# A change to a kernel

A Trainium2 kernel in raw Bass. Each change is traced through the code before it is run; then its result is given, and at the end why.

## The inputs

From the reference program:

~~~python
D_MODEL = 1024
BATCH = 1
SEQ = 512
DEPTH = 1
F32 = jnp.float32
CHUNK = 64
N_BRANCH = 4
BRANCH_WIDTH = D_MODEL
EPS = 1e-6
SSM_HEAD_DIM = 64
SSM_HEADS = BRANCH_WIDTH // SSM_HEAD_DIM
SSM_GROUPS = 4
SSM_STATE = 128
SSM_CONV = 4
SSM_XBC = BRANCH_WIDTH + 2 * SSM_GROUPS * SSM_STATE
LRU_BLOCKS = 16
LRU_BLOCK = BRANCH_WIDTH // LRU_BLOCKS
LRU_CONV = 4
LRU_C = 8.0
RET_HEADS = 8
RET_QK_DIM = 64
RET_V_DIM = BRANCH_WIDTH // RET_HEADS
RET_QK = RET_HEADS * RET_QK_DIM
ROPE_BASE = 10000.0
RWKV_HEAD = 64
RWKV_HEADS = BRANCH_WIDTH // RWKV_HEAD
RWKV_W_LORA = 64
RWKV_A_LORA = 64
RWKV_G_LORA = 128
RWKV_IN = 3 * BRANCH_WIDTH + RWKV_W_LORA + RWKV_A_LORA + RWKV_G_LORA
RWKV_LN_EPS = 64e-5
D_FF = 256 * ((8 * D_MODEL // 3 + 255) // 256)
FFN_CONV = 3
IN_SPLITS = (BRANCH_WIDTH, SSM_XBC, SSM_HEADS,
             BRANCH_WIDTH, BRANCH_WIDTH,
             RET_QK, RET_QK, BRANCH_WIDTH, BRANCH_WIDTH,
             RWKV_IN,
             N_BRANCH * D_MODEL)
def setup_inputs(seed=0):
    out = dict(first_inputs(seed))
    for name, value in second_inputs(seed + 1).items():
        if name != "x":
            out[name + "_2"] = value
    return out
def setup_inputs(seed=0):
    import zlib
    import numpy as np
    out = dict(_drawn_inputs(seed))
    spreads = {}
    factors = {'c_2': 8.0,
     'ctx_2': 8.0,
     'c_ctx_2': 8.0,
     'w_mod_2': 8.0,
     'b_mod_2': 8.0,
     'norm_mix_2': 8.0,
     'norm_ffn_2': 8.0,
     'w_in_2': 8.0,
     'conv_qkv_2': 8.0,
     'a_log_2': 8.0,
     'dt_bias_2': 8.0,
     'gdn_norm_2': 8.0,
     'na_rpb_2': 8.0,
     'w_out_2': 8.0,
     'w_router_2': 8.0,
     'w_gate_2': 8.0,
     'w_up_2': 8.0,
     'w_down_2': 8.0}
    for name, (base, spread) in spreads.items():
        noise = np.random.default_rng([zlib.crc32(name.encode()), seed]).standard_normal(out[name].shape)
        drawn = base * np.exp(spread * noise) if base else spread * noise
        out[name] = __import__('jax').numpy.asarray(drawn.astype(out[name].dtype))
    for name, factor in factors.items():
        out[name] = (out[name] * factor).astype(out[name].dtype)
    return out
~~~

## The kernel

This version passes the check below. Parts that the changes do not touch are left out, as marked.

~~~python
from contextlib import ExitStack
import numpy as np
import concourse.bass as bass
from concourse import mybir
F32 = mybir.dt.float32
ALU = mybir.AluOpType
ACT = mybir.ActivationFunctionType
AX = mybir.AxisListType
P = 128
D = 1024
KT = D // P
T = 512
TT = T // P
# ... lines 14 to 20 left out
H_PL = 0
MRG_PL = 8
RING_PL = 16
RING = 6
WORK = RING_PL + 2 * RING
# ... lines 26 to 96 left out
    both = lambda m: np.concatenate([m[:64, :64], m[:64, :64]], axis=0).astype(np.float32)
# ... lines 98 to 107 left out
def ret_tables():
    lg = np.log1p(-np.exp2(-5.0 - np.arange(8)))
# ... lines 110 to 112 left out
    m = np.exp(lg[:, None, None] * np.abs(l - s)[None]) * seen[None]
# ... lines 114 to 121 left out
        self.sem, self.n = sem, 0
# ... lines 123 to 126 left out
class Core:
    def __init__(self, nc, ctx, dram):
# ... lines 129 to 135 left out
        self.ps = ctx.enter_context(nc.psum_tensor("ps", [P, 8, 512], F32))
        self.loaded = [self.sem(f"loaded{i}") for i in range(RING)]
        self.piece_done = self.sem("piece_done")
        self.pieces = 0
        self.ahead = 0
        self.plan, self.planned = [], 0
# ... lines 142 to 157 left out
    def sb(self, name, n):
        return self.ctx.enter_context(self.nc.sbuf_tensor(name, [P, n], F32))
    def sem(self, name):
        s = (self.phases or self.ctx).enter_context(self.nc.semaphore(name))
        if self.phases:
            self.used.append(s)
        return s
# ... lines 165 to 167 left out
    def clear_retired(self, pool):
# ... lines 169 to 172 left out
    def pl(self, i, n=1):
        return self.arena[:, i * T:(i + n) * T]
# ... lines 175 to 180 left out
    def bank(self, b):
        return self.ps[:, b, :]
def load_phase(k, moves, done=None):
    done = done or k.sem(f"moved{k.nc.next_id()}")
    with k.nc.Block() as block:
        @block.sync
        def _(sp):
            for dst, src in moves:
                sp.dma_start(dst, src).then_inc(done, 16)
            sp.wait_ge(done, 16 * len(moves))
def plan(k, step, *args, ring=False, **more):
    k.plan.append((step, args, more, ring))
def run_plan(k):
    for n, (step, args, more, _) in enumerate(k.plan):
        if step is project_phase or step is down_phase or step is experts_phase or step is rwkv_core_phase or "fills" in more:
            following = []
            for later, a, extra, ring in k.plan[n + 1:]:
                if ring:
                    break
                if later is project_phase:
                    following = [p[0] for j in a[1] for p in j["pieces"]][:RING]
                    break
                if later is down_phase:
                    following = down_pieces(a[1])[:RING]
                    break
                if "fills" in extra:
                    following = [f[0] for f in extra["fills"]][:RING]
                    break
                if later is experts_phase:
                    following = [expert_source(k, *piece) for piece in expert_order()[:RING]]
                    break
            more = dict(more, following=following)
        step(*args, **more)
    k.plan.clear()
def load_following(k, sp, following):
    for i, src in enumerate(following):
# ... lines 217 to 220 left out
class Fill:
    def __init__(self, k, fills, banks, tag):
        self.k, self.fills, self.banks = k, fills, banks
        self.piece0, self.ahead = k.pieces, k.ahead
# ... lines 225 to 227 left out
    def sync(self, sp, following, between=None):
        k = self.k
        for i, (src, _, _) in enumerate(self.fills):
# ... lines 231 to 238 left out
        load_following(k, sp, following)
# ... lines 240 to 254 left out
    def evict(self, act, i, func):
        k = self.k
        act.wait_ge(k.piece_done, self.piece0 + i + 1)
        k.nc.scalar.activation(self.fills[i][2], k.bank(self.banks[i % len(self.banks)]), func).then_inc(self.out, 1)
def job(pieces, rhs, eng, dst, m=P, n=T, **more):
# ... lines 260 to 266 stand in the diff
    piece0, a0, d0, c0, q0 = k.pieces, k.n_act, k.n_dve, k.n_conv, k.n_post
    last_piece, evac, na, nd, nconv, npost, np_ = [], [], 0, 0, 0, 0, 0
    for j in jobs:
        np_ += len(j["pieces"])
        last_piece.append(piece0 + np_)
        if j["eng"] == "A":
            na += 1
            evac.append((k.act_evac, a0 + na))
        else:
            nd += 1
            evac.append((k.dve_evac, d0 + nd))
# ... lines 278 to 291 left out
    moved = k.sem(f"moved{k.nc.next_id()}") if moves else None
    if ahead is not None:
        ahead.begin()
    if side is not None:
        side.begin(jobs, moved, 16 * len(moves))
    def slot(g):
        return k.pl(RING_PL + 2 * (g % RING), 2)
    with nc.Block() as block:
        @block.sync
        def _(sp):
            if ahead is not None:
                ahead.sync(sp)
            for i, (src, _, kn) in enumerate(pieces):
                g = piece0 + i
                if i == RING:
                    if ahead is not None:
                        ahead.sync_later(sp)
                    for dst, other in moves:
                        sp.dma_start(dst, other).then_inc(moved, 16)
                if i < k.ahead:
                    continue
                if g >= RING:
                    sp.wait_ge(k.piece_done, g - RING + 1)
                sp.dma_start(slot(g)[:, :src.shape[-1]], src).then_inc(k.loaded[g % RING], 16)
            if len(pieces) <= RING:
# ... lines 317 to 322 stand in the diff
            block.gpsimd(beside)
        @block.tensor
        def _(pe):
            g = piece0
            if ahead is not None:
                ahead.pe(pe)
            for i, j in enumerate(jobs):
                if side is not None:
                    side.pe(pe, i)
# ... lines 332 to 362 left out
                if tail is not None and i >= 1:
                    tail.add(pe, i - 1)
            if tail is not None:
                tail.add(pe, len(jobs) - 1)
        @block.scalar
        def _(act):
            if ahead is not None:
                ahead.act(act)
            for i, j in enumerate(jobs):
                if j.get("raw") is not None:
                    nc.scalar.activation(j["raw"], j["raw"], ACT.Sigmoid).then_inc(k.post_done, 1)
                if j["eng"] == "A":
# ... lines 375 to 378 left out
                    for lo, hi, func in j.get("parts", [(0, j["m"], j.get("func", ACT.Copy))]):
                        s, o = (src, j["dst"]) if hi - lo == P or j.get("swap") else (src[lo:hi, :], j["dst"][lo:hi, :])
# ... lines 381 to 388 left out
                elif j.get("post"):
                    act.wait_ge(k.conv_done, j["conv_n"])
                    ps = j["post"]
                    for n, (lo, hi, func) in enumerate(ps):
                        ins = nc.scalar.activation(j["dst"][lo:hi, :], j["dst"][lo:hi, :], func)
                    ins.then_inc(k.post_done, 1)
                elif tail is not None:
                    act.wait_ge(*evac[i])
                    tail.square(act, i)
                if side is not None:
                    side.act(act, i)
        @block.vector
        def _(dve):
            link = lambda ins: k.dve_chain(dve, ins)
            def take(i, j):
# ... lines 404 to 423 left out
                elif j.get("gate") is not None:
                    if j.get("needs_n"):
                        dve.wait_ge(k.post_done, j["needs_n"])
                    if j["first"]:
# ... lines 428 to 441 left out
            for i, j in enumerate(jobs):
                if j["eng"] == "D":
                    take(i, j)
                if side is not None:
                    side.dve(dve, i)
    k.pieces += np_
    k.ahead = len(following)
# ... lines 449 to 454 left out
def down_phase(k, jobs, planes, turned, sums, copies, following=(), beside=None, tail=None):
# ... lines 456 to 458 left out
    first = [p[1] for p in jobs[0]["pieces"]]
# ... lines 460 to 489 left out
    def x(p, i, n):
        v = k.pl(planes + first[p] + counts[p] * i, counts[p]).rearrange("p (q t) -> p q t", t=T)
# ... lines 492 to 498 left out
        bank, h = (6, u % 2) if n == "P4" else (3 * (u % 2) + i // 2, i % 2)
# ... lines 500 to 504 left out
    with nc.Block() as block:
        @block.sync
        def _(sp):
            for i, src in enumerate(pieces):
# ... lines 509 to 514 left out
            load_following(k, sp, following)
        if beside is not None:
            block.gpsimd(beside)
        @block.tensor
        def _(pe):
# ... lines 520 to 525 left out
            for s in range(STEPS):
# ... lines 527 to 547 left out
                if tail is not None and u >= 1 and p == 0:
                    tail.add(pe, 2 * u - 2)
                    tail.add(pe, 2 * u - 1)
            if tail is not None:
                tail.add(pe, 2 * PAIRS_ - 2)
                tail.add(pe, 2 * PAIRS_ - 1)
        @block.scalar
        def _(act):
            for u in range(PAIRS_):
# ... lines 557 to 559 left out
                nc.scalar.activation(c1, half(u, "P1"), ACT.Copy).then_inc(copied, 1)
                if tail is not None:
                    for c in (2 * u, 2 * u + 1):
                        act.wait_ge(*evac(c))
                        tail.square(act, c)
# ... lines 565 to 634 left out
    k.ahead = len(following)
# ... lines 636 to 648 left out
def fast_phase(k, jobs, h, following=(), beside=None, moves=(), ahead=None, afterwards=None, tail=None, side=None):
# ... lines 650 to 655 left out
    moved = k.sem(f"moved{k.nc.next_id()}") if moves else None
# ... lines 657 to 663 left out
    for i, j in enumerate(jobs):
# ... lines 665 to 678 left out
    if side is not None:
        side.begin(jobs, moved, 16 * len(moves))
    free = [(b, None) for b in range(6)]
    units = []
    for u in h.units:
        if u[0] == "S":
# ... lines 685 to 687 left out
            units.append(dict(kind="S", s=ns, i=i, set=n, banks=dict(P1=at[0], P5=at[1], P7=at[2], P6=at[3], P2=at[0], P3=at[1], P4=at[2])))
            free += [(b, (k.st_asm, asm0 + 5 * ns + 1)), (c, (k.st_asm, asm0 + 5 * ns + 4)), (a, jobs[i]["evac"]), (d, jobs[i + 1]["evac"])]
            ns += 1
        else:
            _, i = u
            at = free.pop(0)
            units.append(dict(kind="C", i=i, bank=at))
            free.append((at[0], jobs[i]["evac"]))
# ... lines 696 to 721 left out
        before = splits[u["s"] - 1] if u["s"] else None
# ... lines 723 to 746 left out
    with nc.Block() as block:
        @block.sync
        def _(sp):
            if ahead is not None:
                ahead.sync(sp)
            for i, (src, _, kn) in enumerate(pieces):
                g = piece0 + i
                if i == RING:
                    if ahead is not None:
                        ahead.sync_later(sp)
                    for dst, other in moves:
# ... lines 758 to 763 left out
            if len(pieces) <= RING:
                for dst, other in moves:
                    sp.dma_start(dst, other).then_inc(moved, 16)
            load_following(k, sp, following)
            if moves:
                sp.wait_ge(moved, 16 * len(moves))
        @block.gpsimd
        def _(pool):
            if beside is not None:
                beside(pool)
# ... lines 774 to 779 left out
            if afterwards is not None:
                afterwards(pool)
        @block.tensor
        def _(pe):
            def halved(u, n, lhs, rhs, first=True):
                b = u["banks"][n][0]
                for q in range(4):
                    last = nc.tensor.matmul(k.bank(b)[:, 0:HT], lhs[:, q * P:(q + 1) * P], rhs[:, q, :], start=(first and q == 0), stop=(q == 3),
# ... lines 788 to 795 left out
            for ui, u in enumerate(units):
                i = u["i"]
                for n, (at, source, _) in enumerate(h.folds):
# ... lines 799 to 808 left out
                if tail is not None and ui >= 2:
# ... lines 810 to 863 left out
                halved(u, "P2", part(u, 0, 1), h.x(st, 1, 0), first=False).then_inc(k.st_mul, 1)
                pe.wait_ge(*put_together(u, "C22"))
                pe.wait_ge(*summed(u, "S4"))
                halved(u, "P3", plane(u, "S4"), h.x(st, 1, 1), first=False).then_inc(k.piece_done, 1)
                pe.wait_ge(*turned(u, "T4"))
                weights_in(pe, u, 1)
                halved(u, "P4", part(u, 1, 1), h.t(st, 3), first=False).then_inc(k.piece_done, 1)
# ... lines 871 to 874 left out
        def _(act):
# ... lines 876 to 911 left out
            for ui, u in enumerate(units):
                for n, (at, source, dst) in enumerate(h.folds):
                    if at == ui:
                        act.wait_ge(k.folded, n + 1)
                        tiles_ = jobs[source]["n"] // P
                        nc.scalar.activation(dst, k.bank(6)[:, 0:16 * tiles_].rearrange("p (t m) -> p t m", m=16), ACT.Copy).then_inc(k.fold_out, 1)
                js = jobs[u["i"]:u["i"] + (2 if u["kind"] == "S" else 1)]
                sigmoids(js)
                if u["kind"] == "S":
# ... lines 921 to 923 left out
                    nc.scalar.activation(h.c1, k.bank(u["banks"]["P1"][0])[:, 0:HT], ACT.Copy).then_inc(k.st_cop, 1)
# ... lines 925 to 1078 left out
    k.ahead = len(following)
# ... lines 1080 to 1089 left out
    def __init__(self, k, src, dst, weight, scratch, bank=7, n=T, shift=None, early=False, squares=KT):
        self.k, self.src, self.dst, self.weight, self.shift, self.n, self.early = k, src, dst, weight, shift, n, early
# ... lines 1092 to 1127 left out
        ins = self.k.nc.tensor.matmul(self.sums, self.k.const("ones"), self.sq(c), start=(c == 0), stop=(c == KT - 1), skip_group_check=True)
# ... lines 1129 to 1142 left out
class HeadNorm:
    def __init__(self, k, planes, gates, weight, scratch):
        self.k, self.planes, self.gates, self.weight = k, planes, gates, weight
# ... lines 1146 to 1179 left out
    def dve(self, dve):
        k, nc = self.k, self.k.nc
        for c in range(4):
# ... lines 1183 to 1186 left out
            nc.vector.scalar_tensor_tensor(out=x, in0=x, scalar=self.weight, in1=self.gates[c], op0=ALU.mult, op1=ALU.mult).then_inc(self.ready, 1)
# ... lines 1188 to 1224 left out
class TwoNorms:
    def __init__(self, k, last, first, acc, turned, weights, ffn_weight):
        self.k, self.last, self.first, self.acc, self.turned, self.weights, self.ffn_weight = k, last, first, acc, turned, weights, ffn_weight
        first.src_in = lambda eng, c: eng.wait_ge(*last.ready_at(c))
# ... lines 1229 to 1236 left out
    def act(self, act):
        act.wait_ge(self.mods_ok, 1)
        self.k.nc.scalar.activation(self.turned, self.k.bank(6), ACT.Copy).then_inc(self.mods_copied, 1)
# ... lines 1240 to 1269 left out
        ins = k.nc.tensor.matmul(out[32 * g:32 * g + 32, :], wide[:, 3 - row:35 - row], k.pl(acc + n), start=(row == 0), stop=(row == 3),
                                 skip_group_check=True)
# ... lines 1272 to 1298 left out
def mamba_phase(k, z, xs, bt, ct, w, fills=(), following=()):
# ... lines 1300 to 1314 left out
    LEAD, EARLY = 10, 2
    rest = KT * len(fills) - LEAD - EARLY
# ... lines 1317 to 1328 left out
    with nc.Block() as block:
# ... lines 1330 to 1336 left out
        def _(act):
# ... lines 1338 to 1342 left out
            def product_copied(g):
# ... lines 1344 to 1348 left out
                nc.scalar.activation(cb(g)[:, 896:1280], k.bank(2)[:, 0:384], ACT.Copy).then_inc(cb_copied, 1)
# ... lines 1350 to 1467 left out
    k.ahead = len(following)
# ... lines 1469 to 1471 left out
    pl = k.pl
# ... lines 1473 to 1520 left out
    k.ahead = len(following)
# ... lines 1522 to 1526 left out
        self.jobs = jobs
# ... lines 1528 to 1547 left out
def ret_phase(k, q, kk, v, g, y, table, w):
    nc = k.nc
    pl = k.pl
# ... lines 1551 to 1557 left out
    bank = lambda u: k.bank(6 + u % 2)
    TWOS = 4
    with nc.Block() as block:
# ... lines 1561 to 1614 left out
        def _(act):
            nc.scalar.preload_act_table_set("natural_log_exp_and_others")
            def taken(u):
# ... lines 1618 to 1621 left out
                nc.scalar.activation(pl(y + u), bank(u), ACT.Copy).then_inc(y_out, 1)
# ... lines 1623 to 1634 left out
def rwkv_core_phase(k, r, kk, v, sg, a, norm, lora, hs, w, gated, gate_w, merged, last=(), following=()):
    nc = k.nc
    pl = k.pl
# ... lines 1638 to 1647 left out
    S = lambda n: ST[:, (n % 4) * P:(n % 4 + 1) * P]
# ... lines 1649 to 1662 left out
    before = lambda p: k.small[:, EC - 1 + 8 * p:EC + 7 + 8 * p].rearrange("p (i q) -> p i q", q=2)
# ... lines 1664 to 1712 left out
    with nc.Block() as block:
        @block.sync
        def _(sp):
# ... lines 1716 to 1720 left out
            for c in range(KT):
                sp.dma_start(pl(MRG_PL + c), merged[c]).then_inc(merged_in, 16)
# ... lines 1723 to 1962 left out
        def _(act):
            def step_a(p, s):
# ... lines 1965 to 1967 left out
                nc.scalar.activation(Y(p) if s[0] == "Y" else X(p), k.bank(A.index(s) % 2), ACT.Copy).then_inc(a_act, 1)
# ... lines 1969 to 1989 left out
            for b in range(BLOCKS):
                for beat in range(16):
# ... lines 1992 to 1994 left out
                    if b >= 4:
                        p = b - 4
                        if beat == 0:
# ... lines 1998 to 2000 left out
                            nc.scalar.activation(O(p)[half(1), :], k.bank(7)[half(1), :], ACT.Copy).then_inc(o_out, 1)
                            nc.scalar.activation(O(p)[half(0), :], k.bank(4)[half(0), :], ACT.Copy).then_inc(o_out, 1)
# ... lines 2003 to 2031 left out
                    lo, hi = gate_steps(b, beat)
                    for n in range(lo // KT, min(hi // KT, len(last))):
                        act.wait_ge(gate_made, n + 1)
                        nc.scalar.activation(kept(n), k.bank(n % 4), ACT.Copy).then_inc(gate_out, 1)
# ... lines 2036 to 2219 left out
    k.ahead = len(following)
# ... lines 2221 to 2237 left out
def attention_phase(k, q, kt, vt, v, kc, vc, y, w, w2):
    nc = k.nc
    pl = k.pl
# ... lines 2241 to 2255 left out
    with nc.Block() as block:
# ... lines 2257 to 2314 left out
        def _(dve):
            link = lambda ins: k.dve_chain(dve, ins)
            def logits(n):
# ... lines 2318 to 2348 left out
        def _(act):
# ... lines 2350 to 2352 left out
            def store(n):
                h, i = heads[2 * n]
                act.wait_ge(y_ok, n + 1)
                nc.scalar.activation(grid(pl(y + h // 2))[:, :, 16 * i:16 * i + 16], out(n).rearrange("p (r x) -> p r x", r=8), ACT.Copy).then_inc(y_out, 1)
            for t in range(TT):
                act.wait_ge(v_ok, t + 1)
                nc.scalar.activation(v[:, t, :], k.bank(4 + t), ACT.Copy).then_inc(v_out, 1)
            exps(0)
            exps(1)
            for m in range(2 * UNITS):
# ... lines 2363 to 2367 left out
                nc.scalar.activation(PT(m), turned(m), ACT.Copy).then_inc(t_out, 1)
# ... lines 2369 to 2427 left out
        for n, (lo, hi) in enumerate(((0, 4), (4, 6))):
# ... lines 2429 to 2445 left out
        before = sums16.rearrange("p (q b) -> p q b", b=4)[:, :, 0:3].unsqueeze(3).broadcast_to([48, 4, 3, 16])
# ... lines 2447 to 2449 left out
        for lo, hi in FORWARD:
            link(nc.vector.tensor_copy(gc[:, lo:hi], k.bank(7)[:, lo:hi]))
        dve.wait_ge(self.flip_ok, 1)
        for lo, hi in BACKWARD:
# ... lines 2454 to 2465 left out
class GdnSide:
# ... lines 2467 to 2469 left out
        pl = k.pl
# ... lines 2471 to 2478 left out
        self.jobs, self.moved, self.moves = jobs, moved, count
        self.columns = GdnColumns(k, *self.at_columns)
        sem = lambda name: k.sem(f"side_{name}")
# ... lines 2482 to 2535 left out
    def act(self, act, i):
        k, nc = self.k, self.k.nc
        if i == 0:
            act.wait_ge(self.moved, self.moves)
# ... lines 2540 to 2605 left out
def gdn_phase(k, q, kv, ctx_kv, cp, y, planes, late, fills):
    nc = k.nc
    pl = k.pl
# ... lines 2609 to 2619 left out
    S = lambda n, d: S_[2 * (n % 2) + d]
# ... lines 2621 to 2641 left out
    after = lambda g: k.const(("strictTC", "strictC")[direction(g)])
# ... lines 2643 to 2703 left out
    with nc.Block() as block:
        @block.sync
        def _(sp):
# ... lines 2707 to 2709 left out
            for n, (src, _, _) in enumerate(fills):
# ... lines 2711 to 2867 left out
        def _(act):
            def step_m(s, g):
# ... lines 2870 to 2873 left out
                copy = lambda o, i: nc.scalar.activation(o, i, ACT.Copy)
# ... lines 2875 to 2907 left out
            def result(u, n):
                m = 4 * u + n
                act.wait_ge(o_ok, m - 3)
                for d in range(2):
                    o = P * (first_tile(2 * u + d) + tile_at(n, d)) + 64 * half_at(n, d)
                    nc.scalar.activation(pl(y, 4).rearrange("p (h t) -> p h t", h=4)[:, :, o:o + 64], heads(k.bank(5 + d)[:, 0:256]), ACT.Copy).then_inc(o_out, 1)
            for b in range(BLOCKS):
                for beat in range(BEATS):
# ... lines 2916 to 2924 left out
                    if 1 <= b < GROUPS + 1:
                        for s in a_steps(beat):
                            if s[0] == "Y":
# ... lines 2928 to 2931 left out
                                nc.scalar.activation(Y(g), k.bank(A.index(s) % 2), ACT.Copy).then_inc(a_act, 1)
# ... lines 2933 to 3104 left out
def route_phase(k, logits, lg, aff, work, msk, slot_t, ht, loads):
# ... lines 3106 to 3112 left out
    htv = k.pl(ht, 8).rearrange("p (i c) -> p i c", i=TT)
# ... lines 3114 to 3117 left out
    with nc.Block() as block:
        @block.sync
        def _(sp):
            loads(sp)
        @block.vector
        def _(dve):
# ... lines 3124 to 3126 left out
            nc.vector.tensor_tensor(lg, by_token, bc(mx), ALU.subtract).then_inc(sub_ok, 1)
            dve.wait_ge(e_ok, 1)
            link(nc.vector.tensor_reduce(sm, lg, AX.X, ALU.add))
            link(nc.vector.reciprocal(sm, sm))
            nc.vector.tensor_tensor(lg, lg, bc(sm), ALU.mult).then_inc(a_ok, 1)
# ... lines 3132 to 3142 left out
            link(nc.vector.tensor_copy(slot_t, k.bank(1)[:, 0:TT * E].rearrange("p (i e) -> p i e", e=E)))
        @block.scalar
        def _(act):
            act.wait_ge(sub_ok, 1)
            nc.scalar.activation(lg, lg, ACT.Exp).then_inc(e_ok, 1)
            for n in range(8):
                act.wait_ge(h_ok, n + 1)
                nc.scalar.activation(htv[:, n // 2, (n % 2) * 512:(n % 2) * 512 + 512], k.bank(4 + n % 4), ACT.Copy).then_inc(h_out, 1)
        @block.tensor
        def _(pe):
            for i in range(TT):
                ins = nc.tensor.matmul(k.bank(2)[:, i * E:(i + 1) * E], logits[:, i * P:(i + 1) * P], k.const("fold"), start=True, stop=True)
            ins.then_inc(l_ok, 1)
            pe.wait_ge(a_ok, 1)
            for i in range(TT):
                ins = nc.tensor.transpose(k.bank(0)[0:E, i * P:(i + 1) * P], lg[:, i, :], k.const("ident"))
# ... lines 3159 to 3168 left out
            ins.then_inc(back, 1)
def expert_order():
    order = []
    for p in range(PAIRS):
        order += [(m, 2 * p + e, q) for m in ("w_gate", "w_up", "w_down") for q in range(8) for e in range(2)]
# ... lines 3174 to 3186 stand in the diff
    base = k.pieces
    order = expert_order()
    EARLY = RING + len(k.spare_in)
    SLOTS = EARLY + len(late)
    late_in = [k.sem(f"e_late_in{i}") for i in range(len(late))]
    def slot(g):
# ... lines 3193 to 3195 left out
        return k.pl(k.spare[n - RING] if n < EARLY else late[n - EARLY], 2)
    def loaded(g):
# ... lines 3198 to 3200 left out
        return (k.spare_in[n - RING] if n < EARLY else late_in[n - EARLY]), 16 * (turn + 1)
    gu_ok, silu_ok, hid_ok, t_ok, t_out, y_ok, y_out = (k.sem(f"e_{s}") for s in ("gu_ok", "silu_ok", "hid_ok", "t_ok", "t_out", "y_ok", "y_out"))
    sc_ok, sc_out = k.sem("e_sc_ok"), k.sem("e_sc_out")
    sel_ok, gate_ok, x_ok, x_out, g_ok, g_out = (k.sem(f"e_{s}") for s in ("sel_ok", "gate_ok", "x_ok", "x_out", "g_ok", "g_out"))
    norm.src_in = lambda eng, c: eng.wait_ge(sc_out, 8 * (PAIRS - 1) + c + 1)
# ... lines 3206 to 3211 stand in the diff
    SEL, SELG = pl(sel), pl(sel + 1)
    iota = k.const("iota")[:, 0:64].unsqueeze(1).unsqueeze(1).broadcast_to([P, TT, 2, 64])
    of_pair = lambda t, p: t[:, :, 2 * p:2 * p + 2].unsqueeze(3).broadcast_to([P, TT, 2, 64])
    with nc.Block() as block:
        @block.sync
        def _(sp):
            for i, (m, e, q) in enumerate(order):
# ... lines 3219 to 3223 left out
                sp.dma_start(slot(g), expert_source(k, m, e, q)).then_inc(loaded(g)[0], 16)
# ... lines 3225 to 3227 left out
            sp.wait_ge(k.out_done, 16 * KT)
        @block.tensor
        def _(pe):
            g = base
            def gather(p, c):
# ... lines 3233 to 3239 stand in the diff
            def gates(p):
                pe.wait_ge(gate_ok, p + 1)
                for i in range(TT):
                    ins = nc.tensor.transpose(k.bank(2)[:, i * P:(i + 1) * P], SELG[:, i * P:(i + 1) * P], k.const("ident"))
                ins.then_inc(g_ok, 1)
# ... lines 3245 to 3250 left out
                ins.then_inc(t_ok, 1)
            def scatter(u, c):
                if c == 0:
                    pe.wait_ge(y_out, u + 1)
                back = 4 if u == PAIRS - 1 else 2
# ... lines 3256 to 3269 stand in the diff
                            for e in range(2):
                                ins = nc.tensor.matmul(k.bank(b + f)[64 * e:64 * e + 64, :], XE[:, q * P + 64 * e:q * P + 64 * e + 64],
                                                       slot(g + e)[:, f * 512:f * 512 + 512], start=(q == 0), stop=(q == 7))
# ... lines 3273 to 3278 stand in the diff
                    scatter(p - 1, c)
                turn(p)
                for c in range(4, 8 if p >= 1 else 4):
                    scatter(p - 1, c)
                pe.wait_ge(t_out, p + 1)
                for q in range(8):
# ... lines 3285 to 3293 left out
                    if p + 1 < PAIRS and q < 4:
                        gather(p + 1, 2 * q)
                        gather(p + 1, 2 * q + 1)
                    if p + 1 < PAIRS and q == 5:
                        gates(p + 1)
# ... lines 3299 to 3302 left out
                if c >= 3:
                    norm.add(pe, c - 3)
            for c in range(5, KT):
                norm.add(pe, c)
        @block.scalar
# ... lines 3308 to 3314 stand in the diff
            gathered(0, 0)
            gathered(0, 1)
            gates(0)
            for p in range(PAIRS):
                act.wait_ge(gu_ok, p + 1)
# ... lines 3320 to 3322 left out
                nc.scalar.activation(HT[:, 0:512], k.bank(6), ACT.Copy)
                nc.scalar.activation(HT[:, 512:1024], k.bank(7), ACT.Copy).then_inc(t_out, 1)
                if p + 1 < PAIRS:
                    gathered(p + 1, 0)
                    gathered(p + 1, 1)
                    gates(p + 1)
                act.wait_ge(y_ok, p + 1)
                nc.scalar.activation(Y[:, 0:512], k.bank(6), ACT.Copy)
                nc.scalar.activation(Y[:, 512:1024], k.bank(7), ACT.Copy).then_inc(y_out, 1)
            norm.act(act)
        @block.vector
        def _(dve):
            def choose(p):
# ... lines 3336 to 3338 left out
                nc.vector.tensor_tensor(split(SEL), iota, of_pair(slot_t, p), ALU.is_equal).then_inc(sel_ok, 1)
# ... lines 3340 to 3342 left out
                nc.vector.tensor_tensor(split(SELG), split(SEL), of_pair(lg, p), ALU.mult).then_inc(gate_ok, 1)
# ... lines 3344 to 3364 left out
    k.ahead = 0
def mod_products(k, acc, parts, slots):
# ... lines 3367 to 3369 left out
    w = lambda n: k.pl(MRG_PL + 2 * (n % slots), 2)
# ... lines 3371 to 3394 left out
def order(k, dr, out, stage):
    if True:
        nc = k.nc
        pl = k.pl
        H = lambda c: pl(H_PL + c)
        start = FirstNorm(k, lambda c: pl(MRG_PL + c), H, lambda c: k.col("norm_mix", c), WORK + 44 - KT)
        def dump(first, n=8):
            plan(k, load_phase, k, [(out[c * P:(c + 1) * P, :], pl(first + c)) for c in range(n)], k.out_done)
        def tiles(first, n, dst, **more):
            return [job(wtile(dr["w_in"], first + i), H, "A", pl(dst + i), **more) for i in range(n)]
        def convs(first, n, dst, wname, bname, taps, post=None, c0=0, nch=None):
            js = []
            for i in range(n):
                t = [(k.col(wname, (taps - 1 - s) * nch + c0 + i), s) for s in range(taps)]
                js.append(job(wtile(dr["w_in"], first + i), H, "D", pl(dst + i), taps=t,
# ... lines 3410 to 3414 left out
        def paired(n, first=0, lead=0, s=0):
            return [("C", first + i) for i in range(lead)] + [("S", first + i, s) for i in range(lead, n, 2)]
        def halved(units, rhs, t, free, **more):
            return Halves(k, units, [dict(x=x, t=a) for x, a in zip(rhs, t)], free[0:5], free[5:6], **more)
        def merge_filled(y, m, planes, raw, halves, moves=(), ahead=None):
            js = []
            for c in range(KT):
                g = pl(planes[c])
                js.append(job(wtile(dr["w_branch"], 8 * m + c), lambda q: pl(y + q), "D", pl(MRG_PL + c), gate=g,
                              first=(m == 0), raw=g if raw else None))
            plan(k, project_phase, k, js, moves=moves, ahead=ahead, halves=halves)
        def merge(y, m, halves, gates=WORK, moves=()):
            js = []
            for c in range(0, KT, 2):
                for i in (c, c + 1):
                    js.append(job(wtile(dr["w_in"], W_GATE + 8 * m + i), H, "A", pl(gates + i), func=ACT.Sigmoid, signal=True))
                for i in (c, c + 1):
                    js.append(job(wtile(dr["w_branch"], 8 * m + i), lambda q: pl(y + q), "D", pl(MRG_PL + i), gate=pl(gates + i),
                                  first=(m == 0), needs=len(js) - 2))
            plan(k, project_phase, k, js, moves=moves, halves=halves)
# ... lines 3435 to 3438 left out
        plan(k, project_phase, k, js, beside=rest_of_consts(k), ahead=start,
             halves=halved(paired(25, lead=3), [H_PL], [WORK + 46], [WORK + 54 + n for n in range(8)] + [WORK + 24],
                           folds=[(9, 1, k.small[:, 0:64].rearrange("p (i h) -> p i h", h=16))]))
        gates = [w + 22 + n for n in range(5)] + [bt, ct, bt + 1]
        plan(k, mamba_phase, k, z, xs, bt, ct, w, fills=gate_fills(0, gates))
# ... lines 3444 to 3446 left out
        merge_filled(WORK + 8, 0, gates, True, halved(paired(8, lead=2), [WORK + 8], [WORK], [WORK + 52 + n for n in range(9)]),
                     ahead=Norm(k, lambda c: pl(ym + c), lambda c: pl(WORK + 8 + c), lambda c: k.col("ssm_norm", c), ym + 8))
        if stage == "merge0":
            return dump(MRG_PL)
        g, r, i, th, xc = WORK + 8, WORK, WORK + 16, WORK + 24, WORK + 32
        plan(k, project_phase, k, convs(W_LX, 8, xc, "lru_conv_w", "lru_conv_b", 4, nch=8)
                      + tiles(W_LG, 8, g, func=ACT.Gelu_apprx_tanh),
             halves=halved(paired(16), [H_PL], [WORK], [WORK + 16 + n for n in range(9)]))
        js = []
        for c in range(8):
            for wn, bn, dst in (("lru_w_a", "lru_b_a", r), ("lru_w_i", "lru_b_i", i)):
                js.append(job([(dr[wn][:, c * P:(c + 1) * P], 0, 1)], lambda q, c=c: pl(xc + c), "A", pl(dst + c),
                              func=ACT.Sigmoid, bias=k.col(bn, c)))
        plan(k, project_phase, k, js)
        plan(k, lru_phase, k, g, xc, r, i, th, fills=gate_fills(1, range(WORK + 44, WORK + 52)))
# ... lines 3462 to 3464 left out
        merge_filled(g, 1, range(WORK + 44, WORK + 52), False, halved(paired(8), [g], [WORK], [WORK + 16 + n for n in range(9)]), moves=[(pl(cos), dr["cos"]), (pl(sin), dr["sin"]), (pl(table, 8), dr["ret_table"])])
        q, kk, v, y, g, w = WORK, WORK + 4, WORK + 16, WORK + 8, WORK + 24, WORK + 42
        js = tiles(W_RQ, 8, q)
        for i in range(8):
            dst = pl(v, 8).rearrange("p (t c) -> p t c", c=D)[:, :, i * P:(i + 1) * P]
            js.append(job(wtile(dr["w_in"], W_RV + i), H, "D", dst, swap=True, center=k.small[:, 192 + 4 * i:196 + 4 * i]))
        js += tiles(W_RG, 8, g, func=ACT.Silu)
        plan(k, project_phase, k, js, side=RetSide(k, [pl(q + c) for c in range(8)], pl(cos), pl(sin), pl(w)),
             halves=halved(paired(8) + [("C", 8 + i) for i in range(8)] + paired(8, 16), [H_PL], [WORK + 8], [WORK + 44 + n for n in range(9)]))
        plan(k, ret_phase, k, q, kk, v, g, y, table, w)
# ... lines 3475 to 3479 left out
        plan(k, columns_phase, k, [lambda: nc.vector.tensor_scalar(omm, k.col("rwkv_mu", 0, 26), -1.0, 1.0, ALU.mult, ALU.add)])
        js = []
        for i in range(26):
            post = {24: [(0, 64, ACT.Tanh)], 25: [(0, P, ACT.Sigmoid)]}.get(i)
            js.append(job(wtile(dr["w_in"], W_RW + i), H, "D", pl((WORK + i) if i < 24 else lora + i - 24),
                          taps=[(omm[:, i:i + 1], 0), (k.col("rwkv_mu", i), 1)], post=post))
        plan(k, project_phase, k, js, moves=[(dr["spill"][c], pl(MRG_PL + c)) for c in range(8)]
             + [(pl(w, 2), dr["lora_w"]), (pl(w + 2, 2), dr["lora_a"])],
             halves=halved(paired(26), [H_PL], [WORK + 24], [WORK + 32 + n for n in range(7)] + [WORK + 47, WORK + 48]))
        plan(k, rwkv_core_phase, k, rr, kk, vv, sg, aa, rows, lora, lora, w, WORK + 8, WORK + 59, dr["spill"], ring=True,
# ... lines 3490 to 3495 left out
        branch3 = lambda c, **more: job(wtile(dr["w_branch"], 24 + c), lambda q: pl(WORK + 8 + q), "D", pl(MRG_PL + c), gate=gate3(c), first=False, **more)
# ... lines 3497 to 3499 left out
        plan(k, project_phase, k, js, halves=halved(paired(4) + [("C", 4 + i) for i in range(3)] + paired(4, 7), [WORK + 8], [WORK + 32],
                                                    [WORK + 40 + n for n in range(9)]), moves=[(pl(X + c), dr["x"][c * P:(c + 1) * P, :]) for c in range(KT)])
        plan(k, k.retire)
        ffn_norm = NormThenSilu(k, lambda c: pl(X + c), H, lambda c: k.col("norm_ffn", c), WORK + 8, early=True)
        plan(k, project_phase, k, [job(wtile(dr["w_out"], c), lambda q: pl(MRG_PL + q), "D", pl(X + c), add=pl(X + c)) for c in range(KT)],
             halves=halved(paired(8), [MRG_PL], [WORK + 16], [WORK + 24 + n for n in range(9)]), afterwards=k.clear_retired, tail=ffn_norm)
        plan(k, k.reuse_retired)
# ... lines 3507 to 3511 left out
        for c in range(0, FT, 2):
            for i in (c, c + 1):
                js.append(job(wtile(dr["ffn_up"], FT + i), H, "D", pl(hid + i), taps=t(FT + i),
                              bias=k.col("ffn_conv_b", FT + i), post=silu))
            for i in (c, c + 1):
                js.append(job(wtile(dr["ffn_up"], i), H, "D", pl(tmp), taps=t(i), bias=k.col("ffn_conv_b", i),
                              mul=pl(hid + i), needs=len(js) - 2))
        up = Halves(k, [u for i in range(0, 40, 4) for u in (("C", i), ("C", i + 1), ("S", i + 2, 0))] + [("C", i) for i in range(40, 44)], [dict(x=H_PL, t=WORK + 8)], [MRG_PL + 4 + n for n in range(4)] + [WORK + 59], [WORK + 60],
                    pool=False)
        plan(k, project_phase, k, js, beside=mod_products(k, acc, range(0, 4), 2), ahead=ffn_norm, halves=up)
        last_norm = Norm(k, lambda c: pl(X + c), lambda c: pl(X + c), lambda c: k.col("norm_final", c), WORK + 8, early=True, squares=2)
        plan(k, down_phase, k, [job(wtile(dr["ffn_down"], c, FT), lambda q: pl(hid + q), "D", pl(X + c)) for c in range(KT)], hid,
             dict(T2=(H_PL, H_PL + 2, WORK + 10), T3=(H_PL + 4, H_PL + 6, WORK + 12), T4=(MRG_PL + 4, MRG_PL + 6, WORK + 14)),
             [tmp] + [acc + n for n in range(16, 20)], acc + 20, beside=mod_products(k, acc, range(4, 6), 2), tail=last_norm)
        second_block(k, dr, out, stage, X, dump, acc, last_norm)
def second_block(k, dr, out, stage, X, dump, acc, last_norm):
    nc, pl = k.nc, k.pl
# ... lines 3529 to 3538 left out
    Hc = lambda c: pl(MRG_PL, 4)[:, c * CTX:(c + 1) * CTX]
    GQ, GATE, NQ, NKK, NV = WORK + 8, WORK + 20, WORK + 24, WORK + 28, WORK + 32
# ... lines 3541 to 3548 left out
    js.append(job([(dr["w_ab"], 0, 8)], H, "A", pl(NQ), strips=True))
    js.append(job([(dr["w_ab"], 0, 8)], Hc, "A", pl(NQ + 1)[:, 0:CTX], n=CTX, strips=True))
# ... lines 3551 to 3557 left out
    cp, cos, sin = MRG_PL + 4, w + 5, w + 6
    side = GdnSide(k, Hc, lambda c: wc[:, c:c + 1], lambda c: mod(SH1, c, 1), [pl(GQ + c) for c in range(8)], [half(CK, c) for c in range(4)],
                   ab, cp, dict(sq=MRG_PL + 4, ctx_sq=w + 1, ctx_inv=Y, q_rows=NVC, k_rows=NVC + 1, turn=NKC + 1, cos=cos, sin=sin, columns=MRG_PL + 5))
    plan(k, project_phase, k, js, ahead=two, side=side,
         halves=Halves(k, [("C", i) for i in range(22)] + [("S", i, 0) for i in range(22, 38, 2)] + [("C", i) for i in range(38, len(js))],
                       [dict(x=H_PL, t=(NV, NV + 2, w + 1, w + 3))], [w + 9, Y, NKC, MRG_PL + 4, MRG_PL + 5], [w + 7],
                       folds=[(14, 12, ab[:, 0:4, :]), (15, 13, ab[:, 4:6, :])]),
         moves=[(Hc(c), dr["ctx"][c * P:(c + 1) * P, :]) for c in range(KT)] + [(pl(cos), dr["cos2"]), (pl(sin), dr["sin2"])])
    kc = pl(NKC, 2).rearrange("p (c t) -> p c t", t=CTX)
    plan(k, attention_phase, k, NQ, NKK, Y + 4, vt, kc, vct, Y + 4, H_PL, w)
    if stage == "na":
        plan(k, load_phase, k, [(out[c * P:(c + 1) * P, :], pl(Y + 4 + c % 4)) for c in range(8)], k.out_done)
        return
    free = ([NQ + n for n in range(12)] + [NKC + n for n in range(4)] + [H_PL + n for n in range(16) if n != cp - H_PL]
            + [RING_PL + n for n in range(2 * RING)] + [w + n for n in range(10)])
# ... lines 3573 to 3594 stand in the diff
    def tiled(w):
        kk, n = w.shape
        return np.ascontiguousarray(w.reshape(kk // P, P, n // P, P).transpose(2, 1, 0, 3).reshape(n // P, P, kk))
    def narrow(w):
        kk, m = w.shape
# ... lines 3600 to 3638 left out
    for i in range(TT):
        kr, kcol = (np.concatenate([of[t] for t in key_tiles(i)])[None, :] for of in (key_row, key_col))
        qr, qc = r8[:, None], 16 * i + x16[:, None]
        first = np.clip(qc - 8, 0, 48)
        seen = (kcol >= first) & (kcol < first + 16)
# ... lines 3644 to 3665 left out
def kernel(stage="all", **inputs):
# ... lines 3667 to 3672 left out
    for name, v in layout({n: _np.asarray(v) for n, v in inputs.items()}).items():
        arrays[f"in_{name}"] = v
        dr[name] = nc.dram_tensor(f"in_{name}", v.shape, _mybir.dt.from_np(v.dtype), kind="ExternalInput").ap()
    dr["spill"] = nc.dram_tensor("spill", (8, P, T), _mybir.dt.float32, kind="Internal").ap()
# ... lines 3677 to 3680 left out
~~~

## The check

Each version is built for the chip and then run in the instruction-level simulator with its race detector on. The run must end, and the outputs must be finite and agree with the reference within bounds. A version can fail by a data race, a semaphore race, a deadlock, NaN or inf, wrong values, a read of memory that it has not written, or a refusal by the build. The simulator fills memory that was never written with NaN and refuses most reads of bytes that still belong to an earlier tile. The race detector takes semaphore waits and drains, with what follows from them, as order. Queue order serves between TensorE's matmuls and transposes, except in the row-tile case below; on another engine it does not order a compute instruction's write after an earlier compute instruction's read, whatever the distance. It also counts as data races, when nothing orders them, two engines on one PSUM bank and 32-partition quadrant, reads included; two matmuls from different row tiles of one tiling mode into one bank and quadrant; and two Pool instructions in which different Q7 cores both read or both write the same 16 partitions, the cores being counted from each operand's start partition. A wait on an engine's compute instruction covers its earlier compute instructions. Most reads of SBUF or PSUM bytes last written under another tensor's name are refused, padding included.

## Change 1, to the kernel above

~~~diff
--- before.py
+++ after.py
@@ -260,7 +260,7 @@
     return dict(pieces=pieces, rhs=rhs, eng=eng, dst=dst, m=m, n=n, **more)
 def wtile(w, i, kt=KT):
     return [(w[i, :, a * P:min(a + 8, kt) * P], a, min(8, kt - a)) for a in range(0, kt, 8)]
-def project_phase(k, jobs, following=(), beside=None, moves=(), ahead=None, side=None, halves=None, afterwards=None, tail=None):
+def project_phase(k, jobs, following=(), beside=None, moves=(), ahead=None, side=None, halves=None, afterwards=None, tail=None, loads=None):
     if halves is not None:
         return fast_phase(k, jobs, halves, following, beside, moves, ahead, afterwards, tail, side)
     nc = k.nc
@@ -317,6 +317,8 @@
                 for dst, other in moves:
                     sp.dma_start(dst, other).then_inc(moved, 16)
             load_following(k, sp, following)
+            if loads is not None:
+                loads(sp)
             if moves:
                 sp.wait_ge(moved, 16 * len(moves))
         if beside is not None:
@@ -3174,13 +3176,18 @@
     return order
 def expert_source(k, m, e, q):
     return k.dram[m][e, q * P:(q + 1) * P, :]
-def spare_slots(k, spare):
+def spare_slots(k, spare, first):
     k.spare = spare
-    def issue(sp):
-        k.spare_in = [k.sem(f"spare_in{i}") for i in range(len(spare))]
-        for i, piece in enumerate(expert_order()[RING:RING + len(spare)]):
-            sp.dma_start(k.pl(spare[i], 2), expert_source(k, *piece)).then_inc(k.spare_in[i], 16)
-    return issue
+    def issue(sp, lo, hi):
+        for i, piece in enumerate(expert_order()[RING + lo:RING + hi]):
+            k.spare_in.append(k.sem(f"spare_in{lo + i}"))
+            sp.dma_start(k.pl(spare[lo + i], 2), expert_source(k, *piece)).then_inc(k.spare_in[-1], 16)
+    def early(sp):
+        k.spare_in = []
+        issue(sp, 0, first)
+    def rest(sp):
+        issue(sp, first, len(spare))
+    return early, rest
 def experts_phase(k, lg, slot_t, ht, sel, xe, hid, hid_t, ye, gt, x, scale, late, norm, out, following=()):
     nc = k.nc
     pl = k.pl
@@ -3206,6 +3213,7 @@
     k.pieces_end = base + len(order)
     H, HT, Y, XE = pl(hid, 2), pl(hid_t, 2), pl(ye, 2), pl(xe, 2)
     G = lambda p: pl(gt + p % 2)
+    gather_bank = lambda p: 0 if p else 6
     sum_bank = lambda u, c: (4, 5, 0, 1)[c % 4] if u == PAIRS - 1 else 4 + c % 2
     htv = pl(ht, 8).rearrange("p (i c) -> p i c", i=TT)
     split = lambda ap: ap.rearrange("p (i e s) -> p i e s", i=TT, e=2)
@@ -3233,7 +3241,7 @@
                 if c == 0:
                     pe.wait_ge(sel_ok, p + 1)
                 for i in range(TT):
-                    ins = nc.tensor.matmul(k.bank(c // 4)[:, (c % 4) * P:(c % 4 + 1) * P], htv[:, i, c * P:(c + 1) * P],
+                    ins = nc.tensor.matmul(k.bank(gather_bank(p) + c // 4)[:, (c % 4) * P:(c % 4 + 1) * P], htv[:, i, c * P:(c + 1) * P],
                                            SEL[:, i * P:(i + 1) * P], start=(i == 0), stop=(i == TT - 1))
                 if c % 4 == 3:
                     ins.then_inc(x_ok, 1)
@@ -3256,14 +3264,15 @@
                 if c >= back or u >= 1:
                     pe.wait_ge(sc_out, 8 * u + max(c - back + 1, 0))
                 nc.tensor.matmul(k.bank(sum_bank(u, c)), Y[:, c * P:(c + 1) * P], G(u), start=True, stop=True).then_inc(sc_ok, 1)
-            for c in range(8):
+            for c in range(4):
                 gather(0, c)
-            gates(0)
             for p in range(PAIRS):
-                pe.wait_ge(x_out, 2 * p + 2)
-                pe.wait_ge(g_out, p + 1)
                 for b in (0, 2):
                     for q in range(8):
+                        if b == 0 and q % 4 == 0:
+                            pe.wait_ge(x_out, 2 * p + 2 if p else 1 + q // 4)
+                        if b == 2 and q == 0:
+                            pe.wait_ge(g_out, p + 1)
                         pe.wait_ge(*loaded(g))
                         pe.wait_ge(*loaded(g + 1))
                         for f in range(2):
@@ -3273,6 +3282,10 @@
                                 if f == 1:
                                     ins.then_inc(k.piece_done, 1)
                         g += 2
+                        if p == 0 and b == 0 and q < 4:
+                            gather(0, 4 + q)
+                        if p == 0 and b == 0 and q == 4:
+                            gates(0)
                 pe.wait_ge(k.piece_done, g)
                 nc.tensor.nop().then_inc(gu_ok, 1)
                 for c in range(4 if p >= 1 else 0):
@@ -3308,7 +3321,7 @@
         def _(act):
             def gathered(p, n):
                 act.wait_ge(x_ok, 2 * p + n + 1)
-                nc.scalar.activation(XE[:, n * 512:n * 512 + 512], k.bank(n), ACT.Copy).then_inc(x_out, 1)
+                nc.scalar.activation(XE[:, n * 512:n * 512 + 512], k.bank(gather_bank(p) + n), ACT.Copy).then_inc(x_out, 1)
             def gates(p):
                 act.wait_ge(g_ok, p + 1)
                 nc.scalar.activation(G(p), k.bank(2), ACT.Copy).then_inc(g_out, 1)
@@ -3573,22 +3586,23 @@
     plan(k, gdn_phase, k, GQ, lambda c: pl(GQ + 4 + c), lambda c: half(CK, c), cp, Y, free, [CK + n for n in range(4)],
          [(dr["w_out_2"][c][:, 4 * P:KT * P], pl(X + c), mod(GT1, c)) for c in range(2, KT)], ring=True)
     plan(k, k.retire)
+    spare = [MRG_PL + 2 * i for i in range(4)] + [WORK + 28 + 2 * i for i in range(17) if i not in (8, 9)] + [WORK + 44, WORK + 46]
+    early_loads, rest_loads = spare_slots(k, spare, 19)
     head_norm = HeadNorm(k, [pl(Y + c) for c in range(4)], [pl(GATE + c) for c in range(4)], k.col("gdn_norm_2"), H_PL)
     router_norm = Norm(k, lambda c: pl(X + c), H, lambda c: wf[:, c:c + 1], WORK + 8, shift=lambda c: mod(SH2, c), early=True)
     halves_of = lambda c: wtile(dr["w_out_2"], c) if c < 2 else [(dr["w_out_2"][c][:, 0:4 * P], 0, 4)]
     plan(k, project_phase, k, [job(halves_of(c), lambda q: pl(Y + q), "D", pl(X + c), scale=mod(GT1, c), add=pl(X + c)) for c in range(KT)],
-         ahead=head_norm, tail=router_norm, beside=k.clear_retired)
+         ahead=head_norm, tail=router_norm, beside=k.clear_retired, loads=early_loads)
     plan(k, k.reuse_retired)
     if stage == "x2":
         return dump(X)
     ht, ye, sel, gt, xe, hid, hid_t = WORK + 16, WORK + 8, WORK + 10, WORK + 12, WORK + 14, WORK + 24, WORK + 26
-    fill_spare = spare_slots(k, [MRG_PL + 2 * i for i in range(4)] + [WORK + 28 + 2 * i for i in range(17)])
     logits = pl(WORK + 18)
     lg = k.small[:, 128:192].rearrange("p (i e) -> p i e", e=16)
     slot_t = k.small[:, 192:256].rearrange("p (i e) -> p i e", e=16)
     plan(k, project_phase, k, [job([(dr["w_router"], 0, 8)], H, "A", logits, strips=True)],
          ahead=router_norm)
-    plan(k, route_phase, k, logits, lg, WORK + 8, WORK + 9, WORK + 10, slot_t, ht, fill_spare)
+    plan(k, route_phase, k, logits, lg, WORK + 8, WORK + 9, WORK + 10, slot_t, ht, rest_loads)
     final = Norm(k, lambda c: pl(X + c), lambda c: pl(X + c), lambda c: k.col("final_norm_2", c), ht)
     plan(k, experts_phase, k, lg, slot_t, ht, sel, xe, hid, hid_t, ye, gt, X, lambda c: mod(GT2, c), [H_PL + 2 * i for i in range(4)], final, out)
 def layout(a):
~~~

### Trace

1. Hunks in order.
   - `project_phase` gains `loads`, called on the sync queue after `load_following`.
   - `spare_slots` is split: `early` issues spare pieces 0..18, `rest` issues 19..20. It touches `k.spare_in` and the spare planes.
   - `gather_bank` is 6 for p = 0 and 0 otherwise.
   - `gather` writes bank `gather_bank(p) + c // 4`.
   - The p = 0 gather is split: c = 0..3 first, c = 4..7 after gate steps q = 0..3, `gates(0)` after q = 4. The `x_out` and `g_out` waits move inside the loop.
   - ACT's `gathered` reads the new bank.
   - The spare list is reordered, `early_loads` goes to the w_out_2 phase, `rest_loads` to `route_phase`.

2. Spare indices. The list has 4 MRG pairs (8..15 in plane numbers), 17 − 2 = 15 WORK pairs, and WORK+44 and WORK+46 at the end: 21, as before. `issue(sp, 0, 19)` takes `expert_order()[6:25]` and `issue(sp, 19, 21)` takes `[25:27]`. Piece 6+i goes to `spare[i]` with `spare_in[i]`. The consumer uses `k.spare[n - RING]` and `k.spare_in[n - RING]`, and `EARLY = RING + len(k.spare_in)` is 27 because `rest` runs in `route_phase`, before `experts_phase`. `k.spare_in[-1]` is the semaphore just appended. The mapping holds.

3. Which live data can the 19 early loads overwrite during w_out_2? The phase reads `pl(Y + q)`, the gates `pl(GATE + c)` at WORK+20..23, X, the weights in the ring, and columns. The assignment of Y is left out. The excluded pairs WORK+44..47 fit Y..Y+3. The final Y planes Y+4..Y+7 (attention output) would then be WORK+48..51, which are spare entries 14 and 15 and are loaded early. This needs a real test.

4. `halves_of(c)` is `wtile(...)` with eight k tiles for c = 0 and 1, and only tiles 0..3 for c ≥ 2. So Y+4..Y+7 are read by jobs 0 and 1 alone. Each job is one piece: eight pieces. The sync loop for i = 6 waits `piece_done >= piece0 + 1`, and for i = 7 waits `piece0 + 2`, before `loads(sp)`. At value piece0+2 the pieces of jobs 0 and 1 have been consumed. The Trainium skill's TensorE page says MATMULs start and complete in program order, so a piece's final increment covers its earlier reads. The early DMA is issued on the same sequencer after that wait, so the overwrite of WORK+48..51 is ordered. This depends on the increment sitting on the piece's last matmul, in left-out lines; the ring's own slot reuse depends on it too. `load_following` can only add a later wait.

5. Jobs 2..7 still read Y..Y+3 after the early loads. Under the inferred Y these are WORK+44..47, absent from the first 19 entries, and loaded by `rest` in the later route phase. That closes the second half of the suspicion.

6. Other planes: are `wf`, SH2 or GT1 columns inside the early set? The GDN call receives as `free` NQ+0..11 (WORK+24..35), NKC+0..3, H_PL..H_PL+15 except cp, the ring, and w+0..9; CK+0..3 are its late planes. The spare planes outside Y are those planes, plus cp = MRG_PL+4, which is an operand of GDN. Values needed after GDN could not survive in scratch, so `wf` and the modulation columns sit elsewhere. `head_norm` scratch starts at H_PL; even if it reached into MRG, jobs 0 and 1 read its outputs first, so its work precedes `piece_done >= piece0 + 2`. `router_norm` scratch is at WORK+8, its destination H, logits WORK+18, the plane arguments of `route_phase` WORK+8..10, ht WORK+16..23. None is at WORK+28 or above, or in MRG.

7. Semaphores. `early` creates 19 names while the retired set has not been returned: `plan(k, k.reuse_retired)` runs after this phase, whereas before all 21 were created after it. The skill gives 256 semaphores per core. The count live here cannot be formed, since most `k.sem` lines and `retire` are left out. Nothing printed shows exhaustion. It is a residual build risk. The new semaphores are created in the phase after `k.retire`, so the pool's clear is of the retired ones, on the names of that routine; its body is left out.

8. PE trace for p = 0. `gather(0, 0..3)` waits `sel_ok >= 1`, writes bank 6 and increments `x_ok` to 1. ACT's `gathered(0, 0)` waits 1, copies bank 6 into XE[:, 0:512], and raises `x_out` to 1. PE at b = 0, q = 0 waits `x_out >= 1 + 0`. Gate matmuls q = 0..3 read XE columns below 512 and write banks 0 and 1. After them `gather(0, 4..7)` fills bank 7; the one after q = 3 (c = 7) raises `x_ok` to 2. ACT copies bank 7 into XE[:, 512:1024] while nothing reads that half. At q = 4 PE waits `x_out >= 2`. The last q = 7 reads columns up to 1024. Every half is written before its read.

9. Deadlock? ACT needs `x_ok` 1, then 2, then `g_ok` 1. PE issues them in that order, and its waits are `x_out` 1, 2, then `g_out` 1 at b = 2, q = 0; `gates(0)` comes after q = 4, before it. `gate_ok >= 1` comes from DVE's first selection, whose extra waits are left out. If the next selection waits for x_ok 2 or g_ok 1, both are reached without it. Loads wait at most for `piece_done`, never directly on the gather. No cycle is formed.

10. PSUM conflicts. Bank 6 is read by ACT while PE waits `x_out >= 1` at q = 0. Bank 7 is read after `x_ok` 2 while PE stops at q = 4. Bank 2 holds `gates(0)`; ACT reads it while PE writes banks 0 and 1 for q = 5..7, and up matmuls to bank 2 wait `g_out >= 1`. `turn(0)` needs banks 6 and 7, both evacuated at `x_out >= 2`. Route's use of banks 4..7 ends in its own Block. Accumulation flags: each gather column group in bank 7 finishes i = 0..3 before the next starts, and its `start` clears only bank 7, not the open gate groups in 0 and 1.

11. For p ≥ 1, b = 0, q = 0 waits `x_out >= 2p + 2`, and q = 4 repeats it. `gather(p)` still uses banks 0 and 1, matching ACT's `gather_bank(p) + n`. The `g_out >= p + 1` wait now precedes only the bank 2 matmuls; gate matmuls touch neither bank 2 nor G. `scatter(p - 1)` reads `G(p - 1)`, covered by the preceding pair's wait. Last pair p = PAIRS − 1: no further gather, and sum banks 4, 5, 0, 1 are unchanged.

12. SEL overwrite: the next selection must follow gather(0, 7). Whether its left-out wait is on `x_ok` 2 or `g_ok` 1, both are raised after that gather, so the meaning of either count is preserved.

13. Weighing. The riskiest access is the early DMA into WORK+48..51, inferred as the attention output, closed by `sp.wait_ge(k.piece_done, g - RING + 1)` at i = 7 with only jobs 0 and 1 reading those planes. The remaining doubts are the unseen semaphore budget and left-out base addresses. The forecast is a pass.

Verdict before the run: it passes the check (chance of passing: 80 in 100).

### Result

The version passed the check. It also gave the right result on a Trainium2 chip.

## Why change 1 passed

A near version failed with a data race:

~~~text
PsumBankConflict: PSUM bank conflict (core 0): PE WRITE(ps) and the earlier Activation READ(ps) both use PSUM bank 1, partitions 0-31, and nothing orders them: the earlier instruction is Activation instruction #927 and engine PE is only synchronized with Activation instructions through #926.
Prior Instruction I-26080 : ACT Activation wait:S[e_x_ok]>=4 out=[dt.float32@arena_set+22016:[[46080, 128], [1, 512]]] in=[dt.float32@ps_set+512:[[4096, 128], [1, 512]], 0, 1, 0] func=ActivationFunctionType.Copy  update:S[e_x_out]++1
[cut]
~~~

From that version to this one:

~~~diff
--- before.py
+++ after.py
@@ -3271,5 +3271,5 @@
                     for q in range(8):
                         if b == 0 and q % 4 == 0:
-                            pe.wait_ge(x_out, 2 * p + 1 + q // 4)
+                            pe.wait_ge(x_out, 2 * p + 2 if p else 1 + q // 4)
                         if b == 2 and q == 0:
                             pe.wait_ge(g_out, p + 1)
~~~

The place most easily broken is the gate product of pairs p ≥ 1. Their gathers stay in banks 0 and 1 (`gather_bank = lambda p: 0 if p else 6`), and already at q = 0 the product writes `k.bank(b + f)` with b = 0 and f = 0, 1, which is both banks. So ACT must have copied out both before q = 0.

The line that ensures it is `pe.wait_ge(x_out, 2 * p + 2 if p else 1 + q // 4)`. For p = 1 it waits for 4. The near version waited for `2 * p + 1 + q // 4`, which is 3 at q = 0. Its message names the ACT instruction waiting `e_x_ok` >= 4, reading at `ps_set+512`. That is `gathered(1, 1)`, the read of bank 1, whose completion makes `x_out` 4. PE was synchronized only through #926, likely `gathered(1, 0)`. The PE instruction is cut from the message; likely it is the f = 1 matmul at q = 0.

Pair 0 may wait for half: its gathers use banks 6 and 7, the product uses 0 and 1, and q = 0..3 read only XE columns below 512. The kernel before the change waited `2 * p + 2` ahead of the whole loop.

The deciding rule is two engines on one PSUM bank and quadrant without order. The message states it, and the Trainium skill's PSUM page gives it as a hardware error. The near version on a chip: not run.

The trace in hindsight. The forecast was right. Step 11 holds the deciding wait, "q = 0 waits `x_out >= 2p + 2`", but never says that q = 0 writes both banks 0 and 1 while `gathered(p, 1)` may still read bank 1. Step 13 names another access as riskiest.

Step 3 is false in "spare entries 14 and 15": after four MRG pairs and eight WORK pairs (indices 0..11), WORK+48 and WORK+50 are indices 12 and 13. They are still among the first 19.

Steps 3 to 5 guess the base of Y. Step 6 guesses other bases, and steps 7, 9 and 12 rest on left-out lines. The pass settles the build's semaphore doubt and shows no harm from the early loads under the check; it does not confirm the guessed planes.

To carry over. When a wait for several PSUM copies is split by input half, check also which banks the waiting matmuls write: a half-wait is enough only where the first matmuls write no bank and quadrant still being read.
